# A change to a kernel

A Trainium2 kernel in Tile. Each change is traced through the code before it is run; then its result is given, and at the end why.

## The inputs

From the reference program:

~~~python
D_MODEL = 1024
BATCH = 1
SEQ = 512
DEPTH = 1
GRID_W = 64
N_HEADS = 8
HEAD_DIM = 64
ATTN_WIDTH = N_HEADS * HEAD_DIM
CONV_WIDTH = D_MODEL // 2
CONV_K = 3
WIN_ROWS_MAX = 8
WIN_COLS = 16
Q_COL_BLOCK = 16
KEY_COL_SPAN = 32
D_FF = 4 * D_MODEL
EPS = 1e-6
NEG_INF = -1e30
PROJ_SPLITS = [ATTN_WIDTH, ATTN_WIDTH, ATTN_WIDTH, CONV_WIDTH, CONV_WIDTH, CONV_WIDTH, D_MODEL]
PROJ_WIDTH = 3 * ATTN_WIDTH + 3 * CONV_WIDTH + 2 * D_MODEL
DEPTH_2 = 2
N_A_LAYERS = DEPTH_2 // 2
N_B_LAYERS = DEPTH_2 - N_A_LAYERS
D_FF_2 = 2816
RMS_EPS = 1e-6
RWKV_HEAD = 64
RWKV_HEADS = D_MODEL // RWKV_HEAD
DECAY_LORA = 64
AAA_LORA = 64
GATE_LORA = 128
GN_EPS = 64e-5
ATT_HEAD = 64
Q_HEADS = D_MODEL // ATT_HEAD
KV_HEADS = 4
GROUP = Q_HEADS // KV_HEADS
WINDOW = 128
BLOCK = 128
KV_WIDTH = KV_HEADS * ATT_HEAD
MASK_VALUE = -1e30
_drawn_inputs = setup_inputs
def setup_inputs(seed=0):
    out = dict(first_inputs(seed))
    for name, value in second_inputs(seed + 1).items():
        if name != "x":
            out[name + "_2"] = value
    return out
def setup_inputs(seed=0):
    import zlib
    import numpy as np
    out = dict(_drawn_inputs(seed))
    spreads = {}
    factors = {'q_norm_g': 8.0,
     'k_norm_g': 8.0,
     'rwkv_w1_2': 8.0,
     'rwkv_w2_2': 8.0,
     'rwkv_gn_b_2': 3.492,
     'attn_b_q_2': 8.0}
    for name, (base, spread) in spreads.items():
        noise = np.random.default_rng([zlib.crc32(name.encode()), seed]).standard_normal(out[name].shape)
        drawn = base * np.exp(spread * noise) if base else spread * noise
        out[name] = __import__('jax').numpy.asarray(drawn.astype(out[name].dtype))
    for name, factor in factors.items():
        out[name] = (out[name] * factor).astype(out[name].dtype)
    return out
~~~

## The kernel

This version passes the check below. Parts that the changes do not touch are left out, as marked.

~~~python
import bisect
import heapq
import math
from contextlib import ExitStack
import numpy as np
import concourse.bass as bass
import concourse.tile as tile
from concourse import mybir
from concourse._compat import with_exitstack
F32 = mybir.dt.float32
F32R = mybir.dt.float32r
I32 = mybir.dt.int32
AF = mybir.ActivationFunctionType
ALU = mybir.AluOpType
AX = mybir.AxisListType
PSUM = bass.MemoryType.PSUM
P = 128
T = 512
D = 1024
DC = D // P
NEG = -1e30
NA = 56
WARM = 6
BEFORE = 44
SLACKS = {"gn_task": 6.0, "prep": 2.5, "scan_task": 2.0}
GROUPS = ((0, 7), (7, 15), (15, 22))
BANKS = {"m": 4, "t": 4}
URGENT = {"task": 1000, "gn_task": 1000, "run": 1000}
_VEC = {}
def _vec_layout():
    col = 0
    for name, n in [
        ("norm1_g", 8), ("norm2_g", 8), ("norm_g", 96), ("conv_w", 12), ("qk_g", 2), ("mu", 48),
        ("a0", 8), ("k_a", 8), ("r_k", 8), ("gn_g", 8), ("gn_b", 8), ("kv_norm_g", 8),
        ("b_k", 2), ("b_q", 8), ("b_o", 8),
    ]:
        _VEC[name] = col
        col += n
    return col
NVEC = _vec_layout()
C_ID, C_ONES, C_BONES, C_UBLK, C_MA, C_SWA, C_SEL = 0, 128, 256, 384, 512, 640, 896
NCST = C_SEL + 1
R_KK, R_BV, R_SINK = 0, 1024, 1280
NROW = R_SINK + 16
class _Lane:
    def __init__(self):
        self.s, self.e = [], []
    def place(self, ready, dur):
        s, e = self.s, self.e
        i, t = bisect.bisect_right(e, ready), ready
        if i < len(s) and s[i] <= t:
            t, i = e[i], i + 1
        first, begin = i, t
        while i < len(s) and s[i] - t < dur:
            dur -= s[i] - t
            t, i = e[i], i + 1
        t += dur
        end = t
        if i > first or (first > 0 and e[first - 1] >= begin):
            if first > 0 and e[first - 1] >= begin:
                first -= 1
                begin = s[first]
            end = max(t, e[i - 1])
        s[first:i] = [begin]
        e[first:i] = [end]
        return t
class _Emit:
    SLACK = 1.1
    RINGS = {"wr": 3, "wh": 5, "wl": 5}
    def __init__(self):
        self.now, self.q, self.n, self.inside = 0.0, [], 0, False
        self.seq, self.begun = {}, set()
        self.last = self.hot = 0.0
        self.lanes = {k: _Lane() for k in ("act", "vt", "gp", "hw", "dma")}
        self.w, self.r, self.slot, self.ring, self.banks = {}, {}, {}, {}, {k: [] for k in BANKS}
        self.slots = None
        self.urgent = 0
        self.shape, self.pos = (128, 128), (0, 0)
    @staticmethod
    def keys(ap):
        name = ap.tensor.name
        width = ap.ap[0][0]
        if ap.space == bass.MemoryType.DRAM or width < 512:
            return [name]
        c0 = ap.offset % width
        c1 = c0 + sum((n - 1) * s for s, n in ap.ap[1:])
        return [(name, i) for i in range(c0 * 2 // width, c1 * 2 // width + 1)]
    def ready(self, aps):
        return max((self.w.get(k, 0.0) for ap in aps for k in self.keys(ap)), default=0.0)
    def avail(self, aps):
        return max((self.slot.get(ap.tensor.name, 0.0) if ap.space == PSUM else self.ready([ap]) for ap in aps), default=0.0)
    def new(self, ap, tag):
        name, t = ap.tensor.name, 0.0
        if tag in self.RINGS:
            ring = self.ring.setdefault(tag, [])
            if len(ring) >= self.RINGS[tag]:
                t = self.r.get(ring[-self.RINGS[tag]], 0.0)
            ring.append(name)
        elif tag in BANKS:
            banks = self.banks[tag]
            if len(banks) == BANKS[tag]:
                old = min(banks, key=lambda n: self.r.get(n, 1e9))
                t = self.r.get(old, 0.0)
                banks.remove(old)
            banks.append(name)
        elif tag == "a" and self.slots is not None and self.slots:
            t = heapq.heappop(self.slots)
        self.slot[name] = t
        for k in self.keys(ap):
            self.w[k] = t
    def free(self, tiles, n):
        if self.slots is not None:
            for t in [self.r.get(ap.tensor.name, 0.0) for ap in tiles] + [self.now] * n:
                heapq.heappush(self.slots, t)
    def gate(self, outs, t):
        return max([t] + [self.seq.get(ap.tensor.tag, 0.0) for ap in outs if self.is_new(ap)])
    @staticmethod
    def is_dram(ap):
        return ap.space == bass.MemoryType.DRAM
    def is_new(self, ap):
        return not self.is_dram(ap) and ap.tensor.name not in self.begun
    def begin(self, outs, t):
        for ap in outs:
            if self.is_new(ap):
                self.begun.add(ap.tensor.name)
                self.seq[ap.tensor.tag] = max(self.seq.get(ap.tensor.tag, 0.0), t)
    def done(self, outs, aps, t, lat):
        for ap in aps:
            n = ap.tensor.name
            self.r[n] = max(self.r.get(n, 0.0), t)
        for ap in outs:
            for k in self.keys(ap):
                self.w[k] = max(self.w.get(k, 0.0), t + lat) if self.is_dram(ap) else t + lat
    def op(self, eng, name, outs, ins):
        n = 1
        for d in (ins[0] if name == "tensor_reduce" else outs[0]).shape[1:]:
            n *= d
        small = sum(ap.shape[-1] == 1 for ap in ins[1:] if len(ap.shape) == 2)
        if eng == "act":
            dur = (0.05 if ins[0].space == PSUM else 0.094) + n / 1200.0 + 0.093 * small
        elif eng == "gp":
            dur = 0.14 + n * (0.0021 if name == "tensor_tensor" else 0.0002 if name == "memset" else 0.0035)
        else:
            fast = name == "memset" or (name in ("tensor_scalar", "tensor_copy") and ins[0].space != PSUM)
            dur = 0.07 + n / (1920.0 if fast else 960.0) + 0.06 * (small > 0)
        ready = self.gate(outs, self.ready(outs + ins))
        t = self.lanes[eng].place(ready, dur)
        if self.urgent:
            t = min(t, ready + dur + 0.2)
        self.begin(outs, t - dur)
        self.done(outs, outs + ins, t, 0.1)
    def dma(self, out, in_):
        n = 4
        for d in out.shape:
            n *= d
        t = self.lanes["hw"].place(self.gate([out], self.ready([in_] if self.is_dram(out) else [out, in_])), 0.46)
        self.begin([out], t - 0.46)
        t = self.lanes["dma"].place(t + 0.6, n / 340e3 + 0.05)
        self.done([out], [out, in_], t, 1.4)
    def tile_time(self, out, lhsT, dur):
        rows, cols = (ap.ap[0][1] for ap in (lhsT, out))
        shape = (64 if rows == 64 else 32 if rows <= 32 else 128, 64 if cols == 64 else 32 if cols <= 32 else 128)
        pos = (lhsT.offset // lhsT.ap[0][0], out.offset // out.ap[0][0])
        if shape != self.shape:
            dur += 0.09
        elif pos != self.pos:
            dur *= 0.5
        self.shape, self.pos = shape, pos
        return dur
    def pe(self, out, ins, dur):
        start = max(self.now, self.avail([out] + ins))
        if start > self.last + 2.0:
            self.hot = start
        if start < self.hot + 3.0:
            dur *= 2
        self.now = self.last = start + dur
        self.done([out], ins, self.now, 0.25)
    def spawn(self, gen):
        handle = {"done": False}
        self.n += 1
        heapq.heappush(self.q, (self.now, self.n, gen, handle))
        return handle
    def _one(self):
        due, _, gen, handle = heapq.heappop(self.q)
        self.now = max(self.now, due)
        self.urgent = URGENT.get(gen.__name__, 0)
        try:
            wait = next(gen)
        except StopIteration:
            handle["done"] = True
            return
        finally:
            self.urgent = 0
        if isinstance(wait, float):
            due = self.now + wait
        else:
            due = max(self.now, self.avail(wait) + (SLACKS.get(gen.__name__, self.SLACK) if isinstance(wait, tuple) else 0.0))
        self.n += 1
        heapq.heappush(self.q, (due, self.n, gen, handle))
    def need(self, *aps):
        if self.inside:
            return
        t = self.avail(aps)
        self.inside = True
        while self.q and self.q[0][0] <= max(t, self.now):
            self._one()
        self.inside = False
    def until(self, cond):
        assert not self.inside
        self.inside = True
        while not cond():
            self._one()
        self.inside = False
class _Engine:
    def __init__(self, em, tc, eng, name):
        self.em, self.tc, self.eng, self.name = em, tc, eng, name
    def __getattr__(self, op):
        fn = getattr(self.eng, op)
        def call(*args, **kw):
            named = [("out" if i == 0 else "in", v) for i, v in enumerate(args)] + list(kw.items())
            aps = [(k, v) for k, v in named if isinstance(v, bass.AP)]
            outs = [v for k, v in aps if k in ("out", "accum_out")]
            ins = [v for k, v in aps if k not in ("out", "accum_out")]
            if op == "dma_start":
                self.em.dma(outs[0], ins[0])
            else:
                self.em.op(self.name, op, outs, ins)
            if not self.em.urgent or op == "dma_start":
                return fn(*args, **kw)
            with self.tc.high_priority(offset=self.em.urgent):
                return fn(*args, **kw)
        return call
@with_exitstack
def tile_net(ctx: ExitStack, tc: tile.TileContext, a: dict, out: bass.AP, dbg=None, stop=None):
    nc = tc.nc
    dbg = dbg or {}
    cpool = ctx.enter_context(tc.tile_pool(name="cpool", bufs=1))
    apool = ctx.enter_context(tc.tile_pool(name="apool", bufs=NA))
    wpool = ctx.enter_context(tc.tile_pool(name="wpool", bufs=5))
    spool = ctx.enter_context(tc.tile_pool(name="spool", bufs=24))
    hpool = ctx.enter_context(tc.tile_pool(name="hpool", bufs=8))
    psum = ctx.enter_context(tc.tile_pool(name="psum", bufs=1, space=PSUM))
    dram = ctx.enter_context(tc.tile_pool(name="dram", bufs=1, space=bass.MemoryType.DRAM))
    uid = [0]
    def nm(s):
        uid[0] += 1
        return f"{s}{uid[0]}"
    live, peak = [0], [0]
    def A(dt=F32):
        live[0] += 1
        peak[0] = max(peak[0], live[0])
        t_ = apool.tile([P, T], dt, tag="a", name=nm("a"))
        em.new(t_, "a")
        return t_
    def free(*tiles, n=0):
        live[0] -= len(tiles) + n
        em.free(tiles, n)
    def room(n):
        return live[0] + n <= NA
    def S():
        return spool.tile([P, 64], F32, tag="s", name=nm("s"))
    def H():
        return HX()[:, 0:256]
    def HX():
        return hpool.tile([P, 260], F32, tag="h", name=nm("h"))
    def PS(side=None):
        tag = "t" if (em.inside if side is None else side) else "m"
        t_ = psum.tile([P, T], F32, tag=tag, name=nm(tag), bufs=BANKS[tag])
        em.new(t_, tag)
        return t_
    def dump(name, ap):
        if name in dbg:
            dma(out=dbg[name], in_=ap)
    em = _Emit()
    vt, gp, act = _Engine(em, tc, nc.vector, "vt"), _Engine(em, tc, nc.gpsimd, "gp"), _Engine(em, tc, nc.scalar, "act")
    dma = _Engine(em, tc, nc.sync, "sync").dma_start
    MUL, ADD, SUB, MAX = ALU.mult, ALU.add, ALU.subtract, ALU.max
    HALF = (slice(0, 256), slice(256, 512))
    FULL = slice(0, 512)
    cst = cpool.tile([P, NCST], F32, name="cst")
    vec = cpool.tile([P, NVEC], F32, name="vec")
    row = cpool.tile([P, NROW], F32, name="row")
    ident = cst[:, C_ID : C_ID + 128]
    ones = cst[:, C_ONES : C_ONES + 128]
    onecol = cst[:, C_ONES : C_ONES + 1]
    bones = cst[:, C_BONES : C_BONES + 128]
    ublk = cst[:, C_UBLK : C_UBLK + 128]
    mA = cst[:, C_MA : C_MA + 128]
    swam = cst[:, C_SWA : C_SWA + 256]
    def V(name, i=0):
        c = _VEC[name] + i
        return vec[:, c : c + 1]
    def mm(out_, lhsT, rhs, start=True, stop=True):
        nc.tensor.matmul(out_, lhsT=lhsT, rhs=rhs, start=start, stop=stop)
        n = 1
        for d in rhs.shape[1:]:
            n *= d
        m = lhsT.shape[-1]
        dur = 0.0025 + (max(n, 2 * m if m > 64 else m) if rhs.dtype == F32R else n * 4) / 2400.0
        em.pe(out_, [lhsT, rhs], em.tile_time(out_, lhsT, dur))
    def mm3(ps, sh, sl, mh, ml, start, stop):
        mm(ps, sh, mh, start, False)
        mm(ps, sh, ml, False, False)
        mm(ps, sl, mh, False, stop)
    def transpose(out_, in_):
        nc.tensor.transpose(out_, in_, ident[: in_.shape[0], : in_.shape[0]])
        em.pe(out_, [in_], em.tile_time(out_, in_, 0.11))
    def tt(eng, out_, in0, in1, op):
        eng.tensor_tensor(out=out_, in0=in0, in1=in1, op=op)
    def copy(out_, in_, scale=None):
        if scale is None:
            act.activation(out=out_, in_=in_, func=AF.Copy)
        else:
            act.activation(out=out_, in_=in_, func=AF.Copy, scale=scale)
    def wload(src, n, rows=P, eng=None):
        raw = wpool.tile([P, 1024], F32, tag="wr", name=nm("wr"), bufs=3)
        hi = wpool.tile([P, 1024], F32R, tag="wh", name=nm("wh"))
        lo = wpool.tile([P, 1024], F32R, tag="wl", name=nm("wl"))
        for t_, tag in ((raw, "wr"), (hi, "wh"), (lo, "wl")):
            em.new(t_, tag)
        dma(out=raw[:rows, :n], in_=src)
        copy(hi[:rows, :n], raw[:rows, :n])
        tt(eng or vt, lo[:rows, :n], raw[:rows, :n], hi[:rows, :n].bitcast(F32), SUB)
        return hi, lo
    def split_into(pair, src, cols=FULL, scale=None, eng=None):
        hi, lo = pair[0][:, cols], pair[1][:, cols]
        copy(hi, src, scale)
        if scale is None:
            tt(eng or vt, lo, src, hi.bitcast(F32), SUB)
        else:
            vt.scalar_tensor_tensor(out=lo, in0=src, scalar=scale, in1=hi.bitcast(F32), op0=MUL, op1=SUB)
    def pair():
        return A(F32R), A(F32R)
    def split(src, scale=None, eng=None):
        pr = pair()
        split_into(pr, src, FULL, scale, eng)
        return pr
    def gemm(ps, w, n, ks, xs, cols=FULL, first=None, last=None, eng=None):
        first, last = ks[0] if first is None else first, ks[1] - 1 if last is None else last
        hi, lo = wload(w[n, :, ks[0] * 128 : ks[1] * 128], (ks[1] - ks[0]) * 128, eng=eng)
        for k in range(*ks):
            sl = slice((k - ks[0]) * 128, (k - ks[0] + 1) * 128)
            em.need(ps[:, cols], hi[:, sl], lo[:, sl], xs[k][0][:, cols], xs[k][1][:, cols])
            mm3(ps[:, cols], hi[:, sl], lo[:, sl], xs[k][0][:, cols], xs[k][1][:, cols], k == first, k == last)
    def gemm_head(w, ns, xs, ready):
        pss = [PS() for _ in ns]
        ws = [wload(w[n], 1024) for n in ns]
        for hf in range(2):
            em.until(lambda: ready(hf))
            cols = HALF[hf]
            for k in range(DC):
                sl = slice(k * 128, (k + 1) * 128)
                for ps, (hi, lo) in zip(pss, ws):
                    em.need(ps[:, cols], hi[:, sl], lo[:, sl], xs[k][0][:, cols], xs[k][1][:, cols])
                    mm3(ps[:, cols], hi[:, sl], lo[:, sl], xs[k][0][:, cols], xs[k][1][:, cols], k == 0, k == DC - 1)
        return pss
# ... lines 357 to 370 left out
    def rsqrt_(y, v, tmp):
        vt.tensor_scalar(out=y.bitcast(I32), in0=v.bitcast(I32), scalar1=1, scalar2=None, op0=ALU.logical_shift_right)
        vt.tensor_scalar(out=y.bitcast(I32), in0=y.bitcast(I32), scalar1=-1.0, scalar2=float(0x5F3759DF), op0=MUL, op1=ADD)
        for _ in range(3):
            vt.scalar_tensor_tensor(out=tmp, in0=y, scalar=-0.5, in1=y, op0=MUL, op1=MUL)
            tt(vt, tmp, tmp, v, MUL)
            vt.scalar_tensor_tensor(out=y, in0=tmp, scalar=1.5, in1=y, op0=ADD, op1=MUL)
    class Stat:
        def __init__(self, eps=1e-6, pre=None, post=None):
            self.acc, self.rb, self.s = A(), None, S()
            self.y = self.s[:, 0:4]
            self.first, self.ready = [True, True], [False, False]
            self.eps, self.pre, self.post = eps, pre, post
        def add(self, src, cols=FULL, eng=None):
            hs = [hf for hf in range(2) if cols in (FULL, HALF[hf])]
            if self.first[hs[0]]:
                act.activation(out=self.acc[:, cols], in_=src, func=AF.Square)
                for hf in hs:
                    self.first[hf] = False
            else:
                q = A()
                act.activation(out=q[:, cols], in_=src, func=AF.Square)
                tt(eng or gp, self.acc[:, cols], self.acc[:, cols], q[:, cols], ADD)
                free(q)
        def task(self, hf, bcast=True):
# ... lines 396 to 412 left out
            if bcast:
# ... lines 414 to 417 left out
                ps = PS()
                mm(ps[:, 0:256], ones, d)
                if self.rb is None:
                    self.rb = A()
                copy(self.rb[:, HALF[hf]], ps[:, 0:256])
            self.ready[hf] = True
        def all(self):
            return self.ready[0] and self.ready[1]
    def when(cond, fn):
        def g():
            while not cond():
                yield 0.25
            fn()
        return em.spawn(g())
    def attention(units, depth):
        state = {"next": 0, "busy": 0}
        def run(u):
            yield from u()
            state["busy"] -= 1
        while state["next"] < len(units) or state["busy"]:
            while state["busy"] < depth and state["next"] < len(units):
                em.spawn(run(units[state["next"]]))
                state["next"] += 1
                state["busy"] += 1
            yield 0.1
# ... lines 443 to 446 left out
    for _ in range(WARM):
        mm(ps[:, 0:256], t_[:, 0:128], t_)
    x, xs, wq = [], [], {}
    for c in range(DC):
        x.append(A())
        dma(out=x[c], in_=a["x"][:, c * T : (c + 1) * T])
        if c == 0:
            dma(out=vec, in_=a["vec"])
        for k, n in {0: ((0, 1), (1, 1)), 2: ((2, 2),), 4: ((4, 2),)}.get(c, ()):
            hi, lo = wload(a["w_qkv"][0][:, k * 512 : (k + n) * 512], n * 512)
            for i in range(n):
                wq[k + i] = (hi[:, i * 512 : (i + 1) * 512], lo[:, i * 512 : (i + 1) * 512])
        if c == 0:
            xs.append(split(x[0], V("norm1_g", 0)))
    dma(out=cst, in_=a["cst"])
    xs += [split(x[c], V("norm1_g", c)) for c in range(1, DC)]
    st = Stat()
    for c in range(DC):
        st.add(x[c], eng=vt if c % 2 else gp)
    for hf in range(2):
        em.spawn(st.task(hf))
    y1, y1s = st.y, []
    def squared():
        t_ = S()
        tt(vt, t_[:, 0:4], y1, y1, MUL)
        y1s.append(t_)
    when(st.all, squared)
    def qk_part(part, pss):
        raw, ss = [], S()
        for j in range(4):
# ... lines 477 to 481 left out
            vt.tensor_reduce(out=ss[:, 8 * j : 8 * j + 8], in_=sq.rearrange("p (h d) -> p h d", h=8), axis=AX.X, op=ADD)
        while not y1s:
            yield 0.25
        s2 = S()
        f, tmp, v = s2[:, 0:32], s2[:, 32:64], ss[:, 0:32]
        v3, f3 = (t_.rearrange("p (j h) -> p j h", j=4) for t_ in (v, f))
        tt(vt, v3, v3, y1s[0][:, 0:4].unsqueeze(2).broadcast_to([P, 4, 8]), MUL)
        vt.tensor_scalar(out=v, in0=v, scalar1=1.0 / 64, scalar2=1e-6, op0=MUL, op1=ADD)
        rsqrt_(f, v, tmp)
        vt.scalar_tensor_tensor(out=f3, in0=f3, scalar=0.125 if part == 0 else 1.0,
                                in1=y1.unsqueeze(2).broadcast_to([P, 4, 8]), op0=MUL, op1=MUL)
        for j in range(4):
            t3 = raw[j].rearrange("p (h d) -> p h d", h=8)
            tt(vt, t3, t3, f[:, 8 * j : 8 * j + 8].unsqueeze(2).broadcast_to([P, 8, 64]), MUL)
        for c in range(4):
            ps = PS()
# ... lines 498 to 528 left out
    VAR = (0, 1, 1, 2)
    ya = [None] * 4
    bias_t, po_t = {}, {}
    def na_unit(hp, j):
        HE = [(e, slice(64 * e, 64 * e + 64)) for e in range(2)]
        def unit():
            for hd in (2 * hp, 2 * hp + 1):
                if hd not in bias_t:
                    bias_t[hd] = bias_p.tile([P, 768], F32, tag="bias", name=nm("bias"))
# ... lines 538 to 574 left out
    with tc.tile_pool(name="bpool", bufs=4) as bias_p:
# ... lines 576 to 589 left out
            def tap(o, s, w):
                vt.scalar_tensor_tensor(out=cv[:, o[0] : o[1]], in0=z[:, s[0] : s[1]], scalar=w,
                                        in1=cv[:, o[0] : o[1]], op0=MUL, op1=ADD)
# ... lines 593 to 602 left out
    def rows_first(ap):
        return ap.rearrange("p (c r) -> p r c", r=8)
    def natural(ap):
        return ap.rearrange("p (r c) -> p r c", c=64)
# ... lines 607 to 630 left out
    class Entry:
        def __init__(self, gname=None, gidx=0):
            self.gname, self.gidx = gname, gidx
            self.xs = [pair() for _ in range(DC)] if gname else None
            self.st = Stat()
            self.n = [0, 0]
        def add(self, c, cols=FULL):
            if self.xs:
                split_into(self.xs[c], h[c][:, cols], cols, V(self.gname, self.gidx + c))
            self.st.add(h[c][:, cols], cols)
            for hf in range(2):
                if cols in (FULL, HALF[hf]):
                    self.n[hf] += 1
                    if self.n[hf] == DC:
                        em.spawn(self.st.task(hf))
        def full(self, hf):
            return self.n[hf] == DC
# ... lines 648 to 668 left out
        def mlp_hidden(j, ps):
            r = A()
            act.activation(out=r, in_=ps, func=AF.Relu)
            vt.scalar_tensor_tensor(out=r, in0=ps, scalar=0.0, in1=r, op0=MAX, op1=MUL)
            hid[j] = split(r, eng=gp)
# ... lines 674 to 689 left out
        def mlp_out(n, ps, cols):
            t_ = A()
            tt(vt, t_[:, cols], ps[:, cols], r2[:, cols], MUL)
            tt(vt, h[n][:, cols], t_[:, cols], h[n][:, cols], ADD)
            if gi == 3:
                en2.add(n, cols)
# ... lines 696 to 715 left out
    def post_norm(hf, o, so, gidx, on_h):
        yield from so.task(hf)
        cols = HALF[hf]
        for c in range(DC):
            oc = o[c] if o[c].shape[1] == 256 else o[c][:, cols]
            tt(gp if c % 4 == 3 else vt, oc, oc, so.rb[:, cols], MUL)
            vt.scalar_tensor_tensor(out=h[c][:, cols], in0=oc, scalar=V("norm_g", gidx + c),
                                    in1=h[c][:, cols], op0=MUL, op1=ADD)
            on_h(c, cols)
            if c % 2:
                yield 0.0
    class Finish:
        def __init__(self, h, en):
            self.h, self.en = h, en
            self.o, self.h_t = {}, {}
            em.spawn(self.turn())
        def turn(self):
            for j in range(4):
                while not self.en.full(j // 2):
                    yield 0.25
                for c in range(2):
                    ps, hs = PS(), self.h[4 * c : 4 * c + 4]
                    yield (ps, *hs)
                    for i in range(4):
                        transpose(ps[:, i * 128 : (i + 1) * 128], hs[i][:, j * 128 : (j + 1) * 128])
                    self.h_t[j, c] = A()
                    copy(self.h_t[j, c], ps)
        def group(self, lo_, hi_, hid, halves):
            def x_of(k, j):
                if lo_ == 0:
                    xh, xl, b = *hid[k], j
                else:
                    xh, xl, b = *halves[j // 2][k], j % 2
                return xh[:, b * 128 : (b + 1) * 128], xl[:, b * 128 : (b + 1) * 128]
# ... lines 750 to 764 left out
            def step(k, j):
                (xh, xl), (hi, lo) = x_of(k, j), ws[k]
                em.need(pss[j], xh, xl, hi, lo)
                mm3(pss[j], xh, xl, hi, lo, k == ks[0], k == ks[1] - 1)
            def load(k):
                n = min(2, ks[1] - k)
                hi, lo = wload(a["w_out_t"][c][:, k * 512 : (k + n) * 512], n * 512)
                for i in range(n):
                    ws[k + i] = hi[:, i * 512 : (i + 1) * 512], lo[:, i * 512 : (i + 1) * 512]
# ... lines 774 to 815 left out
    def ffn(layer, i, en, on_h=None, on_last=None):
# ... lines 817 to 825 left out
        for lo_, hi_ in GROUPS:
            hid, waits = {}, []
            def hidden(j, pg, pu):
# ... lines 829 to 834 left out
                def fn():
                    s_ = A()
                    tt(vt, s_, pg, st.rb, MUL)
                    act.activation(out=s_, in_=s_, func=AF.Silu)
                    tt(vt, s_, pu, s_, MUL)
                    if lo_ == 0:
                        split_into(hid[j], s_, eng=gp)
                    else:
                        for hf in range(2):
                            split_into(halves[hf][j], s_[:, HALF[hf]], slice(0, 256), eng=gp)
                if st.all():
                    fn()
                else:
                    waits.append(when(st.all, fn))
            js = list(range(lo_, hi_))
            if lo_ == 0:
# ... lines 851 to 854 left out
            for j in js:
                if j >= 3:
                    em.until(lambda: all(w_["done"] for w_ in waits))
                pg, pu = PS(), PS()
                gemm(pg, w_in, j, (0, 8), en.xs)
# ... lines 860 to 886 left out
    def spill(dst, t_):
        dma(out=dst, in_=t_)
    en_kv, en_f = None, None
    def on_h3(c, cols):
        nonlocal en_kv
        if en_kv is None:
            en_kv = Entry("kv_norm_g")
        en_kv.add(c, cols)
    hsp = dram.tile([DC, P, T], F32, name="hsp")
    lgd, kd_, kkd, vtd, bond = ({(q, j): dram.tile([P, T], F32, name=f"{n_}{q}{j}") for q in range(2) for j in range(4)}
                                for n_ in ("lg", "kt", "kkt", "vt", "bon"))
    rd, ad, gd = ([dram.tile([DC, P, 256], F32, name=f"{n_}{hf}") for hf in range(2)] for n_ in ("rd", "ad", "gd"))
    vd = [dram.tile([256, D], F32, name=f"vd{hf}") for hf in range(2)]
    def fetch(src):
        t_ = A()
        dma(out=t_, in_=src)
        return t_
    def fetch_q(d, q, j):
        t_ = A()
        dma(out=t_.rearrange("p (q t) -> p q t", q=4),
                          in_=d[j // 2][4 * q : 4 * q + 4, :, (j % 2) * 128 : (j % 2 + 1) * 128].rearrange("q p t -> p q t"))
        return t_
    def rwkv(on_h):
        nonlocal h
        live[0] = BEFORE
# ... lines 912 to 914 left out
        R_, W_, K_, V_, A_, G_ = range(6)
        LORA = {W_: ("w1", 64), A_: ("a1", 64), G_: ("g1", 128)}
        ORDER = [(0, K_), (0, W_), (0, A_), (0, R_), (0, V_), (0, G_), (1, K_), (1, W_), (1, A_), (1, R_), (1, V_), (1, G_)]
        LAST_A = [x for x in ORDER if x[0] == 0][-1]
        mixed = {x: [] for x in ORDER}
        made, used, flags = [0], [0], {}
        AHEAD = 8
        EARLY = 10
        MARGIN = [2]
        turn = [0]
        def alt():
            turn[0] += 1
            return gp if turn[0] % 2 else vt
# ... lines 928 to 963 left out
        def mix_task():
            for hf, i in ORDER:
                for c in range(DC):
                    while made[0] >= used[0] + (AHEAD if (hf, i) in ORDER[:4] else 8) or (hf, c) not in ud or not room(MARGIN[0]):
                        yield 0.25
                    mixed[hf, i].append(mix_chunk(i, c, hf))
                    made[0] += i not in LORA or c % 2
                    if hf == 1 and i == ORDER[-1][1]:
                        free(ud[1, c])
                    if hf == 0 and (hf, i) == LAST_A:
                        free(ud[0, c])
                    yield mixed[hf, i][max(c - 2, 0)]
# ... lines 976 to 980 left out
        em.slots = [0.0] * (NA - live[0])
        def take(hf, i, k):
            em.until(lambda: len(mixed[hf, i]) > k)
            return mixed[hf, i][k]
# ... lines 985 to 1000 left out
        def lora1(w, m, hf, i):
            ps = PS()
            for k in range(DC):
                x_ = take(hf, i, k)[0]
                w_ = w[k * m // 512][:, k * m % 512 : k * m % 512 + m]
                em.need(ps[:m, HW], w_, x_)
                mm(ps[:m, HW], w_, x_, k == 0, k == DC - 1)
                if k % 2:
                    used[0] += 1
                    free(x_)
            mixed[hf, i] = None
            return ps
        def kkrow(wh):
            return row[:, R_KK + 512 * wh : R_KK + 512 * wh + 512]
# ... lines 1015 to 1070 left out
        def load_raw(src, n, rows=P):
            ts = [A() for _ in range(0, n, 512)]
            for i, t_ in enumerate(ts):
                dma(out=t_[:rows, :], in_=src[:, 512 * i : 512 * i + 512])
            return ts
        def lora2(hf, w, rows, mid, done_):
            ws = load_raw(a[w], 1024, rows)
            for n in range(DC):
                p2 = PS()
                w_ = ws[n // 4][0:rows, (n % 4) * 128 : (n % 4 + 1) * 128]
                yield (p2, w_, mid)
                mm(p2[:, HW], w_, mid[0:rows, :])
                done_(n, p2)
            free(*ws)
        def a_task(hf, ps):
            x_ = A()
            mid = x_[:, HW]
            copy(mid[0:64, :], ps[0:64, HW])
            def fin(n, p2):
                t_ = H()
                act.activation(out=t_, in_=p2[:, HW], func=AF.Sigmoid, bias=V("a0", n))
                spill(ad[hf][n], t_)
            yield from lora2(hf, "a2", 64, mid, fin)
            free(x_)
            flags["a", hf] = True
        def g_task(hf, ps):
            x_ = A()
            mid = x_[:, HW]
            act.activation(out=mid, in_=ps[:, HW], func=AF.Sigmoid)
            def fin(n, p2):
                t_ = H()
                copy(t_, p2[:, HW])
                spill(gd[hf][n], t_)
            yield from lora2(hf, "g2", 128, mid, fin)
            free(x_)
            flags["g", hf] = True
# ... lines 1107 to 1123 left out
        E, ARB, BKN, TT, PC, F = {}, {}, {}, {}, {}, {}
        done = {"prep": -1, "scan": [-1, -1], "z": [-1, -1]}
        fsc = [dram.tile([2, 32, 1024], F32, name=f"fsc{j}") for j in range(4)]
        xsc = [dram.tile([2, 8, 128, 64], F32, name=f"xsc{j}") for j in range(4)]
# ... lines 1128 to 1133 left out
        def prep(q, j):
# ... lines 1135 to 1153 left out
            def tv(t_, pr, c, x0=0, x1=64):
                return t_.rearrange("p (q c t) -> p q c t", q=4, c=2)[pr, :, c, x0:x1]
# ... lines 1156 to 1159 left out
            for c in range(2):
# ... lines 1161 to 1176 left out
                for p in range(4):
                    for e in range(2):
                        pr = slice(64 * e, 64 * e + 64)
                        mm(pas[e][:, p * 128 : (p + 1) * 128], bk[pr, p * 128 : (p + 1) * 128], E[q, e, cg][pr, p * 128 : (p + 1) * 128])
                for e in range(2):
                    pr, qr = slice(64 * e, 64 * e + 64), slice(64 - 64 * e, 128 - 64 * e)
                    ee = E[q, e, cg]
                    p4 = pas[e].rearrange("p (q f) -> p q f", q=4)
                    copy(f4[pr, c], p4[pr, :, 0:64])
                    tt(vt, rb4[pr, c], p4[pr, :, 64:128], mA[pr, 64:128].unsqueeze(1).broadcast_to([64, 4, 64]), MUL)
                    tt(vt, ee.rearrange("p (q f) -> p q f", q=4)[qr], p4[qr], mA[qr].unsqueeze(1).broadcast_to([64, 4, 128]), MUL)
                pn = PS()
                for p in range(4):
# ... lines 1190 to 1204 left out
            free(r_, k2)
            prepped[0] += 1
            if prepped[0] % 2 == 0:
                em.spawn(inverse(j))
            em.spawn(bonus(q, j, rk))
        def bonus(q, j, rk):
            while not flags.get(("v", j // 2, q)):
                yield 0.3
            vT = fetch(vtd[q, j])
            yield [vT, rk]
            pbn = PS()
            yield (pbn, rk)
            mm(pbn, bones, rk)
            tt(vt, vT, pbn, vT, MUL)
            spill(bond[q, j], vT)
            free(vT, rk)
        def inverse(j):
            at = ipool.tile([P, 1024], F32, tag="iat", name=nm("iat"))
            X = A()
            for w in range(2):
                dma(out=at[64 * w : 64 * w + 64, :], in_=fsc[j].rearrange("b u f -> (b u) f"))
            gp.memset(X, 0.0)
            for w in range(2):
                gp.memset(X[64 * w : 64 * w + 64, w:T:34], 1.0)
            yield [at, X]
            X4, A4 = X.rearrange("u (k i) -> u k i", i=32), at.rearrange("u (k i) -> u k i", k=32)
            for i in range(31):
                m, r = 31 - i, i // 2 + 1
                sh = [P, r, m]
                tmp = H()
                o = tmp[:, 0 : r * m].rearrange("u (k i) -> u k i", i=m)
                xo = X4[:, 0:r, i + 1 : 32]
                tt(gp, o, X4[:, 0:r, i : i + 1].broadcast_to(sh), A4[:, i : i + 1, i + 1 : 32].broadcast_to(sh), MUL)
                tt(gp, xo, xo, o, ADD)
                if i % 2:
                    yield [xo,]
            xd = xsc[j].rearrange("q u (e b k w) (c i) -> b w c (q u e) k i", e=2, b=2, w=2, c=2)
            for w in range(2):
                for b in range(2):
                    p0 = 64 * w + 32 * b
                    dma(out=xd[b, w, b], in_=X4[p0 : p0 + 32])
            free(X)
            tiles = []
            for q in range(2):
                t_ = A()
                dma(out=t_.rearrange("p (u i) -> p u i", u=8), in_=xsc[j][q].rearrange("u p i -> p u i"))
                tiles.append(t_)
            RA, RB = ([slice(64 * e + o_, 64 * e + o_ + 32) for e in range(2)] for o_ in (0, 32))
            UE = [(u, e, slice(u * 32, u * 32 + 32)) for u in range(8) for e in range(2)]
            for q in range(2):
                t_, f = tiles[q], F.pop((q, j))
                t8 = t_.rearrange("p (u i) -> p u i", u=8)
                pt = PS()
                yield (pt, t_)
                for u, e, cs in UE:
                    mm(pt[RA[e], cs], t8[RA[e], u, 0:32], ident[RA[e], RA[e]])
                t11 = H()
                for e in range(2):
                    copy(t11[RA[e], :], pt[RA[e], 0:256])
                pg = PS()
                yield (pg, t11)
                for u, e, cs in UE:
                    mm(pg[RB[e], cs], f[RA[e], u * 64 + 32 : u * 64 + 64], t11[RA[e], cs])
                g_ = H()
                for e in range(2):
                    copy(g_[RB[e], :], pg[RB[e], 0:256])
                pw = PS()
                yield (pw, g_)
                for u, e, cs in UE:
                    mm(pw[RA[e], cs], g_[RB[e], cs], t8[RB[e], u, 32:64])
                for e in range(2):
                    copy(t8[RA[e], :, 32:64], pw[RA[e], 0:256].rearrange("p (u i) -> p u i", u=8))
                TT[q, j] = t_
                free(f)
        prepped, scanned = [0], [0]
        def prep_task():
            for n in range(8):
                j, q = n // 2, n % 2
                hf = j // 2
                while not all(flags.get(n_) for n_ in (("k", hf, q), ("lg", hf), ("a", hf), ("r", hf, q))):
                    yield 0.3
                while n >= prepped[0] + 2 or not room(12):
                    yield 0.3
                em.spawn(prep(q, j))
                yield 0.3
        zq = {}
        def gn_task(q, j, py):
            while ("g", j // 2) not in flags:
                yield 0.3
            bon, gg = fetch(bond[q, j]), fetch_q(gd, q, j)
# ... lines 1295 to 1302 left out
            vt.tensor_scalar(out=mean, in0=mean, scalar1=1.0 / 64, scalar2=None, op0=MUL)
            tt(gp, y3, y3, mean.unsqueeze(2).broadcast_to([P, 8, 64]), SUB)
            sq = A()
            act.activation(out=sq, in_=yn, func=AF.Square)
            vt.tensor_reduce(out=v, in_=sq.rearrange("p (h d) -> p h d", h=8), axis=AX.X, op=ADD)
            vt.tensor_scalar(out=v, in0=v, scalar1=1.0 / 64, scalar2=64e-5, op0=MUL, op1=ADD)
            rsqrt_(f, v, tmp)
            tt(gp, y3, y3, f.unsqueeze(2).broadcast_to([P, 8, 64]), MUL)
            pt = PS()
            yield (pt, yn)
# ... lines 1313 to 1332 left out
        Y = {}
        def scan_task(q):
            snat = py = None
            def SV():
                return ipool.tile([P, T], F32, tag="sv", name=nm("sv"), bufs=7)
# ... lines 1338 to 1399 left out
                def yo(e, p):
                    return py[e][par * 64 : par * 64 + 64, p * 64 : p * 64 + 64]
# ... lines 1402 to 1436 left out
        def post(hf, o, hs, so):
            yield from so.task(hf)
            for c in range(DC):
                tt(gp if c % 4 == 3 else vt, o[c], o[c], so.rb[:, HALF[hf]], MUL)
                vt.scalar_tensor_tensor(out=hs[c], in0=o[c], scalar=V("norm_g", 24 + c), in1=hs[c], op0=MUL, op1=ADD)
                dma(out=hs1[c, :, HALF[hf]], in_=hs[c])
                hv[hf].add(c, hs[c])
                if c % 2:
                    free(o[c], hs[c])
                    yield 0.0
# ... lines 1447 to 1505 left out
    hs1 = dram.tile([DC, P, T], F32, name="hs1")
    HW = slice(0, 256)
    class Half:
        def __init__(self, st, hf, gidx):
            self.st, self.hf, self.gidx, self.xs = st, hf, gidx, []
        def add(self, c, src):
            x_ = A(F32R)
            self.xs.append((x_[:, HW], x_[:, 256:512]))
            split_into(self.xs[c], src, HW, V("norm_g", self.gidx + c))
            self.st.add(src, HALF[self.hf])
            if self.full():
                em.spawn(self.st.task(self.hf))
        def full(self):
            return len(self.xs) == DC
# ... lines 1520 to 1524 left out
        o, hid, tiles = ([], []), ({}, {}), []
# ... lines 1526 to 1536 left out
            def hidden(hf, ps):
                def fn():
                    s_, x_ = H(), A(F32R)
                    tt(vt, s_, ps[:, HW], st.rb[:, HALF[hf]], MUL)
                    act.activation(out=s_, in_=s_, func=AF.Silu)
                    tt(vt, s_, ps[:, 256:512], s_, MUL)
                    hid[hf][j] = (x_[:, HW], x_[:, 256:512])
                    split_into(hid[hf][j], s_, HW, eng=gp)
                return when(lambda: st.ready[hf], fn)
# ... lines 1546 to 1559 left out
        def group_in(gi, hfs):
            ws = []
            for j in range(*groups[gi]):
                ws += rows_in(j, hfs)
                if len(ws) > 2:
                    em.until(lambda: all(w_["done"] for w_ in ws[:-2]))
                yield None
            em.until(lambda: all(w_["done"] for w_ in ws))
# ... lines 1568 to 1584 left out
    with tc.tile_pool(name="ipool", bufs=1) as ipool:
        mixing = rwkv(on_h3)
        ffn(0, 0, en, en_r.add, on_last=lambda: next(mixing))
        for _ in mixing:
# ... lines 1589 to 1592 left out
    kvpool = ctx.enter_context(tc.tile_pool(name="kvpool", bufs=1))
# ... lines 1594 to 1607 left out
    for n in range(2):
# ... lines 1609 to 1611 left out
        for e in range(2):
# ... lines 1613 to 1615 left out
            kd.append(tuple(kvpool.tile([P, T], F32R, name=nm("kd")) for _ in range(2)))
            split_into(kd[-1], d)
    for j in range(4):
        t_ = kvpool.tile([P, 256], F32, name=nm("vsh"))
# ... lines 1620 to 1623 left out
    def on_h4(c, cols):
        nonlocal en_a
        if en_a is None:
            en_a = Entry("norm_g", 48 + 16)
        en_a.add(c, cols)
# ... lines 1629 to 1636 left out
    HP = (slice(0, 64), slice(64, 128))
    def q_out(n, ps):
        def fn():
            t_, lo = A(), A(F32R)
            tt(vt, t_, ps, en_a.st.rb, MUL)
            act.activation(out=t_, in_=t_, func=AF.Identity, scale=0.125, bias=bq[:, n : n + 1])
            qts[n] = pair()
            for e in range(2):
                hi = qts[n][e][HP[e], :]
                copy(hi, t_[HP[e], :])
                tt(gp, lo[HP[e], :], t_[HP[e], :], hi.bitcast(F32), SUB)
                dma(out=qts[n][e][HP[1 - e], :].bitcast(F32), in_=lo[HP[e], :].bitcast(F32))
            q_ready[n] = True
# ... lines 1650 to 1726 left out
    same = (i[:, None] // 64) == (i[None, :] // 64)
# ... lines 1728 to 1750 left out
def _wt(w):
    k, n = w.shape
    return np.ascontiguousarray(w.reshape(k // 128, 128, n // 128, 128).transpose(2, 1, 0, 3).reshape(n // 128, 128, k))
def _wn(w, ncol=512):
    k, n = w.shape
    return np.ascontiguousarray(w.reshape(k // 128, 128, n // ncol, ncol).transpose(2, 1, 0, 3).reshape(n // ncol, 128, -1))
def _cols(v):
    return v.reshape(-1, 128).T
# ... lines 1759 to 1765 left out
    def put(name, arr):
        c = _cols(arr)
        vec[:, _VEC[name] : _VEC[name] + c.shape[1]] = c
# ... lines 1769 to 1817 left out
def unpack(o):
    return np.ascontiguousarray(o.reshape(P, 4, D).transpose(1, 0, 2).reshape(1, T, D))
def kernel(**inputs):
# ... lines 1821 to 1825 left out
    arrays, aps = {}, {}
    for name, arr in packed.items():
        arrays[f"in_{name}_dram"] = arr
        aps[name] = nc.dram_tensor(f"in_{name}_dram", arr.shape, F32, kind="ExternalInput").ap()
    out = nc.dram_tensor("out_0_dram", (P, DC * T), F32, kind="ExternalOutput").ap()
# ... lines 1831 to 1835 left out
~~~

## The check

Each version is built for the chip and then run in the instruction-level simulator with its race detector on. The run must end, and the outputs must be finite and agree with the reference within bounds. A version can fail by a data race, a semaphore race, a deadlock, NaN or inf, wrong values, a read of memory that it has not written, or a refusal by the build. The simulator fills memory that was never written with NaN and refuses most reads of bytes that still belong to an earlier tile. Tile gives a tile its slot at its first write; tiles of one tag take their slots in the order in which the code first writes them, while other ready work may be reordered; a deadlock over slots is found when the kernel is built.

## Change 1, to the kernel above

~~~diff
--- before.py
+++ after.py
@@ -21,6 +21,7 @@
 NEG = -1e30
 NA = 56
 WARM = 6
+WARMED = 40.0
 BEFORE = 44
 SLACKS = {"gn_task": 6.0, "prep": 2.5, "scan_task": 2.0}
 GROUPS = ((0, 7), (7, 15), (15, 22))
@@ -76,6 +77,7 @@
         self.slots = None
         self.urgent = 0
         self.shape, self.pos = (128, 128), (0, 0)
+        self.filler, self.bank, self.opened = None, None, set()
     @staticmethod
     def keys(ap):
         name = ap.tensor.name
@@ -137,18 +139,19 @@
             n *= d
         small = sum(ap.shape[-1] == 1 for ap in ins[1:] if len(ap.shape) == 2)
         if eng == "act":
-            dur = (0.05 if ins[0].space == PSUM else 0.094) + n / 1200.0 + 0.093 * small
+            dur = (0.05 if ins[0].space == PSUM else 0.094) + max(n, 32) / 1200.0 + 0.093 * small
         elif eng == "gp":
-            dur = 0.14 + n * (0.0021 if name == "tensor_tensor" else 0.0002 if name == "memset" else 0.0035)
+            dur = 0.2 + n * (0.0026 if name == "tensor_tensor" else 0.0002 if name == "memset" else 0.0035)
         else:
             fast = name == "memset" or (name in ("tensor_scalar", "tensor_copy") and ins[0].space != PSUM)
-            dur = 0.07 + n / (1920.0 if fast else 960.0) + 0.06 * (small > 0)
+            slow = n < 1024 and not fast and all(ap.space != PSUM for ap in outs + ins)
+            dur = max(0.12, 0.07 + n / (1920.0 if fast else 560.0 if slow and len(ins) > 2 else 780.0 if slow else 960.0) + 0.06 * (small > 0))
         ready = self.gate(outs, self.ready(outs + ins))
         t = self.lanes[eng].place(ready, dur)
         if self.urgent:
             t = min(t, ready + dur + 0.2)
         self.begin(outs, t - dur)
-        self.done(outs, outs + ins, t, 0.1)
+        self.done(outs, outs + ins, t, 0.2)
     def dma(self, out, in_):
         n = 4
         for d in out.shape:
@@ -174,14 +177,22 @@
         if start < self.hot + 3.0:
             dur *= 2
         self.now = self.last = start + dur
+        self.opened.add((out.tensor.name, out.offset))
         self.done([out], ins, self.now, 0.25)
+    def fill(self, ap, until):
+        ap = ap if ap is not None else self.bank
+        if self.filler is None or ap is None or self.now < WARMED:
+            return
+        while until - self.now > 0.25 and self.slot.get(ap.tensor.name, 0.0) <= self.now:
+            self.filler(ap, (ap.tensor.name, ap.offset) not in self.opened)
     def spawn(self, gen):
         handle = {"done": False}
         self.n += 1
-        heapq.heappush(self.q, (self.now, self.n, gen, handle))
+        heapq.heappush(self.q, (self.now, self.n, gen, handle, None))
         return handle
     def _one(self):
-        due, _, gen, handle = heapq.heappop(self.q)
+        due, _, gen, handle, bank = heapq.heappop(self.q)
+        self.fill(bank, due)
         self.now = max(self.now, due)
         self.urgent = URGENT.get(gen.__name__, 0)
         try:
@@ -195,16 +206,21 @@
             due = self.now + wait
         else:
             due = max(self.now, self.avail(wait) + (SLACKS.get(gen.__name__, self.SLACK) if isinstance(wait, tuple) else 0.0))
+        bank = None
+        if isinstance(wait, tuple):
+            bank = next((ap for ap in wait if ap.space == PSUM and len(ap.shape) == 2), None)
         self.n += 1
-        heapq.heappush(self.q, (due, self.n, gen, handle))
+        heapq.heappush(self.q, (due, self.n, gen, handle, bank))
     def need(self, *aps):
         if self.inside:
             return
         t = self.avail(aps)
         self.inside = True
+        self.bank = aps[0] if aps[0].space == PSUM else None
         while self.q and self.q[0][0] <= max(t, self.now):
             self._one()
-        self.inside = False
+        self.fill(None, t)
+        self.inside, self.bank = False, None
     def until(self, cond):
         assert not self.inside
         self.inside = True
@@ -296,15 +312,20 @@
         for d in rhs.shape[1:]:
             n *= d
         m = lhsT.shape[-1]
-        dur = 0.0025 + (max(n, 2 * m if m > 64 else m) if rhs.dtype == F32R else n * 4) / 2400.0
+        dur = 0.0134 * (1 if rhs.dtype == F32R else 2) + (max(n, 2 * m if m > 64 else m) if rhs.dtype == F32R else n * 4) / 2400.0
         em.pe(out_, [lhsT, rhs], em.tile_time(out_, lhsT, dur))
+    def zero_product(out_, start):
+        n = min(128, out_.shape[-1])
+        mm(out_[:, 0:n], cst[:, C_SEL : C_SEL + 1].broadcast_to([P, out_.shape[0]]), ones[:, 0:n], start, start)
+        if start:
+            em.opened.discard((out_.tensor.name, out_.offset))
     def mm3(ps, sh, sl, mh, ml, start, stop):
         mm(ps, sh, mh, start, False)
         mm(ps, sh, ml, False, False)
         mm(ps, sl, mh, False, stop)
     def transpose(out_, in_):
         nc.tensor.transpose(out_, in_, ident[: in_.shape[0], : in_.shape[0]])
-        em.pe(out_, [in_], em.tile_time(out_, in_, 0.11))
+        em.pe(out_, [in_], em.tile_time(out_, in_, 0.22))
     def tt(eng, out_, in0, in1, op):
         eng.tensor_tensor(out=out_, in0=in0, in1=in1, op=op)
     def copy(out_, in_, scale=None):
@@ -459,6 +480,7 @@
         if c == 0:
             xs.append(split(x[0], V("norm1_g", 0)))
     dma(out=cst, in_=a["cst"])
+    em.filler = zero_product
     xs += [split(x[c], V("norm1_g", c)) for c in range(1, DC)]
     st = Stat()
     for c in range(DC):
@@ -1219,6 +1241,8 @@
             spill(bond[q, j], vT)
             free(vT, rk)
         def inverse(j):
+            while inverted[0] < j:
+                yield 0.3
             at = ipool.tile([P, 1024], F32, tag="iat", name=nm("iat"))
             X = A()
             for w in range(2):
@@ -1238,6 +1262,7 @@
                 tt(gp, xo, xo, o, ADD)
                 if i % 2:
                     yield [xo,]
+            inverted[0] += 1
             xd = xsc[j].rearrange("q u (e b k w) (c i) -> b w c (q u e) k i", e=2, b=2, w=2, c=2)
             for w in range(2):
                 for b in range(2):
@@ -1276,7 +1301,7 @@
                     copy(t8[RA[e], :, 32:64], pw[RA[e], 0:256].rearrange("p (u i) -> p u i", u=8))
                 TT[q, j] = t_
                 free(f)
-        prepped, scanned = [0], [0]
+        prepped, scanned, inverted = [0], [0], [0]
         def prep_task():
             for n in range(8):
                 j, q = n // 2, n % 2
~~~

### Trace

1. The hunks, in order.
 - `WARMED = 40.0` is a new constant.
 - `_Emit` gains `filler`, `bank` and `opened`.
 - The `op` cost constants change, and the latency passed to `done` goes from 0.1 to 0.2. These are model numbers only.
 - `pe` records `(out.tensor.name, out.offset)`. `fill` issues filler products.
 - `spawn` and `_one` carry a fifth heap field `bank`. `need` sets `self.bank` and fills up to `t`.
 - `mm` and `transpose` model times change.
 - `zero_product` writes the first up to 128 columns of a PSUM operand, from `cst` column 896 (stationary) and `ones` (moving).
 - `em.filler = zero_product` is set after the `cst` DMA.
 - `inverse` waits on `inverted[0] < j` and later increments it. The list is created beside `prepped`.

2. Does the heap still unpack? Both pushes give five fields: `(self.now, self.n, gen, handle, None)` and `(due, self.n, gen, handle, bank)`. The pop takes five. `self.n` is unique, so comparison never reaches `gen`. No other push is printed.

3. Is the filler operand legal, and written?
 - `cst` has `NCST = 897` columns, so `896:897` is the last one and is in bounds.
 - `.broadcast_to([P, out_.shape[0]])` gives an access pattern of 128 partitions and a free step of 0. Dim 0 still steps one row, which is what the Trainium skill asks of a compute operand.
 - The moving operand is `ones[:, 0:n]`, n at most 128, F32 like the stationary one. The output lies within one bank.
 - `em.keys` computes c0 = c1 = 896, and `tile_time` reads 128 rows from `ap[0][1]`.
 - `dma(out=cst, in_=a["cst"])` precedes the assignment of `filler`, and Tile orders the PE read behind that DMA.

4. Is column 896 zero? The values come from `_consts`, which is left out. Every other block of `cst` has an alias in `tile_net` (`ident`, `ones`, `bones`, `ublk`, `mA`, `swam`); no printed line reads `C_SEL`. If the column were nonzero, accumulating fillers would corrupt sums. No printed line shows that, so it stays an open risk.

5. Does an accumulating filler keep the sum? Take `gemm` with ks = (0, 8).
 - At k = 0, offset (ps, 0) is not in `opened`, so a filler is `mm(..., start=True, stop=True)`. `em.pe` adds the key, then `em.opened.discard` removes it, so a second filler also starts. The real `mm3` then has `k == first` and starts again, overwriting the zeros.
 - At k = 4 the key is present. The filler has start False and stop False, and adds 0 where the bits are set by the first product.
 - At k = 7 the fillers come before the last `mm3`; none follows it through this `need`.
 - Full-width and half-width operands both have at least 128 columns, so the filler stays inside them.

6. Does a starting filler clear another group's bits? The Trainium skill's PSUM page says a first matmul clears bits over the whole 2 KiB bank in the quadrants written.
 - In `gemm_head`, half 0 runs k = 0..7 to the end before half 1, and each `ps` has its own bank. A filler at half 1 (offset 256) clears bits of finished columns 0:256. Data stays and nothing more is added there. This closes.
 - `lora1` has one group, `ps[:m, HW]`, and the filler uses 64 or 128 output partitions to match.
 - `rows_in` places gate and up halves in one bank and is partly left out. Two groups open at once with ordinary starts would already break each other there; the exact flags are unseen.

7. Can a filler hit a bank in which several products have ended? After the transposes of `Finish.turn`, bits of columns 0:128 are cleared by later starts, so a non-starting filler would overwrite them with 0. That needs a second tuple yield of the same bank. In `turn`, `yield (ps, *hs)` comes once, before the transposes. In `inverse`, `(pt, t_)`, `(pg, t11)` and `(pw, g_)` each name a fresh bank. `bonus` and `lora2` do likewise. Yields in `scan_task`, `na_unit` and `sw_unit` are left out or partly so. In printed code a PSUM tile in a tuple is waited on through `avail`, which uses its slot time, so it marks a bank about to be written.

8. Does early first writing of a bank alter slot order?
 - In `_one`, the task's bank is filled immediately before `next(gen)` runs that task, so its "t" order is kept.
 - With no task bank, the fill goes to `self.bank`, the bank that the main program is about to write, ahead of side tasks. Main alone first writes "m" tiles in these paths, so order within that tag holds.
 - Could the slot's previous reader be still unemitted? `fill` tests `self.slot.get(...) <= self.now`, yet `new` gives 0.0 when no read of the old tile is recorded. Then a filler could be traced ahead of the `st.task` product that its slot's release needs.
 - For `ffn`, `em.until(lambda: all(w_["done"] for w_ in waits))` runs before `PS()` once j >= 3, so those reads are recorded. `group_in` has a similar wait. For j < 3 the loop skips that wait, and the lines under `if lo_ == 0:` are left out.
 - `until` asserts it is outside and `need` has reset `self.bank = None`, so no main bank is filled during it.

9. Does `fill` end? Each filler adds at least about 0.0268 + 512/2400 = 0.24 to `now` (halved when only the position changes, still positive). The condition `until - self.now > 0.25` therefore fails in time.

10. Does the `inverse` gate stop anything for ever? For j = 0, `0 < 0` is false. It runs 31 trips and sets `inverted` to 1. For j = 1 the gate then opens; j = 3 opens after three increments. The increment precedes the DMAs, and nothing before it waits on a later `inverse`. Spawn order follows `prepped % 2`: `prep_task` admits n only while n < prepped + 2, so q = 0, 1 of one j are started ahead of the next j. The gate precedes the allocations of `iat` and `X`, so a waiting task holds neither. All closure names exist before a generator runs.

11. Do changed times break ordering? They move emission order; Tile adds the waits. Fillers sharing a bank with ACT or DVE readers are ordered by Tile's same-bank tracking. A shifted order could pack `apool` differently, but `room(12)` and `MARGIN` still gate the new tiles.

12. Weighing. No printed line gives a certain failure. The riskiest new access is the non-starting filler into an open bank, closed by the `opened` key set in `pe` and by one fresh bank per tuple yield. Remaining risks are zeroed columns in hidden units (F) and a slot cycle after the reordering (D). The forecast is that it passes.

Verdict before the run: it passes the check (chance of passing: 63 in 100).

### Result

The version passed the check. It also gave the right result on a Trainium2 chip.

## Why change 1 passed

A near version deadlocked:

~~~text
DeadlockException: Deadlock detected!
Tile iat1849_10383 (needed by I-10385, InstDMACopy from kernel.py::244) is waiting for a slot of tag 'iat' of pool 'ipool' (bufs=1); all of that tag's slots are held by iat1724_9923.
Tile m1918_10662 (needed by I-10696, InstMatmult from kernel.py::309) is waiting for a slot of tag 'm' of pool 'psum' (bufs=4); all of that tag's slots are held by m1783_10151, m1784_10152, m1785_10153, m1786_10154.
Tile wh2153_11891 (needed by I-11894, InstActivation from kernel.py::244) is waiting for a slot of tag 'wh' of pool 'wpool' (bufs=5); all of that tag's slots are held by wh2007_11059, wh2100_11587, wh2107_11633, wh2125_11745, wh2141_11836.
[cut]
~~~

From that version to this one:

~~~diff
--- before.py
+++ after.py
@@ -140,10 +140,11 @@
         small = sum(ap.shape[-1] == 1 for ap in ins[1:] if len(ap.shape) == 2)
         if eng == "act":
-            dur = (0.05 if ins[0].space == PSUM else 0.094) + n / 1200.0 + 0.093 * small
+            dur = (0.05 if ins[0].space == PSUM else 0.094) + max(n, 32) / 1200.0 + 0.093 * small
         elif eng == "gp":
-            dur = 0.14 + n * (0.0021 if name == "tensor_tensor" else 0.0002 if name == "memset" else 0.0035)
+            dur = 0.2 + n * (0.0026 if name == "tensor_tensor" else 0.0002 if name == "memset" else 0.0035)
         else:
             fast = name == "memset" or (name in ("tensor_scalar", "tensor_copy") and ins[0].space != PSUM)
-            dur = 0.07 + n / (1920.0 if fast else 960.0) + 0.06 * (small > 0)
+            slow = n < 1024 and not fast and all(ap.space != PSUM for ap in outs + ins)
+            dur = max(0.12, 0.07 + n / (1920.0 if fast else 560.0 if slow and len(ins) > 2 else 780.0 if slow else 960.0) + 0.06 * (small > 0))
         ready = self.gate(outs, self.ready(outs + ins))
         t = self.lanes[eng].place(ready, dur)
@@ -151,5 +152,5 @@
             t = min(t, ready + dur + 0.2)
         self.begin(outs, t - dur)
-        self.done(outs, outs + ins, t, 0.1)
+        self.done(outs, outs + ins, t, 0.2)
     def dma(self, out, in_):
         n = 4
@@ -1241,4 +1242,6 @@
             free(vT, rk)
         def inverse(j):
+            while inverted[0] < j:
+                yield 0.3
             at = ipool.tile([P, 1024], F32, tag="iat", name=nm("iat"))
             X = A()
@@ -1260,4 +1263,5 @@
                 if i % 2:
                     yield [xo,]
+            inverted[0] += 1
             xd = xsc[j].rearrange("q u (e b k w) (c i) -> b w c (q u e) k i", e=2, b=2, w=2, c=2)
             for w in range(2):
@@ -1298,5 +1302,5 @@
                 TT[q, j] = t_
                 free(f)
-        prepped, scanned = [0], [0]
+        prepped, scanned, inverted = [0], [0], [0]
         def prep_task():
             for n in range(8):
~~~

Most exposed is tag `iat`: `inverse` takes `at` from `ipool`, opened with `bufs=1`, so each `inverse` needs the single slot the one before it holds.

`yield [xo,]` lets tasks interleave. Without a gate, a later `inverse` can trace its `iat` load before an earlier one has traced its remaining reads of `A4`.

Now `while inverted[0] < j: yield 0.3` stands before the tile, and `inverted[0] += 1` after all 31 trips. Every read of the old `iat` is thus traced before the next `iat` is first written, so none of the reads that its release waits for is traced after that write.

The near version lacks those lines. Its message says `iat1849_10383` waits for the slot held by `iat1724_9923`; likely two inverses overlapped. The `m` and `wh` waits belong to the same reported stall. How they join it is not shown; the message is cut and does not print the chain.

The kernel before the change has no gate either. Likely its emission order kept the inverses apart; no printed line enforces that. The fillers of this change move the model's clock. The two versions also differ in the `op` cost numbers and the latency given to `done`, which move emission order too; the gate alone on the near version is not run.

That `iat` has one slot comes from the code's `bufs=1` and the message; that the slot is held until the tile's last reader is how Tile releases a tile. The near version gives no program for a chip.

The trace in hindsight. The forecast was right. Step 10 came nearest: the gate precedes the allocations and a waiting task holds neither `iat` nor `X`. It never named the single `iat` slot as the thing protected.

False in step 4: "no printed line reads `C_SEL`"; `NCST = C_SEL + 1` and `zero_product` both do.
False in step 10: "The increment precedes the DMAs"; the two loads of `at` come before it, only the `xd` stores and later ones follow.

Step 10 also showed only that preps start in order, not that they finish so. `prep` is partly left out.

Steps 4, 6, 7 and 8 leaned on left-out lines. The pass settles, for this build, the doubts over column 896, the hidden yields and a slot cycle; the right result on the chip supports the values there.

To carry over. When a change shifts the emission order of interleaved tasks, check each tag with `bufs=1`: where reads of the old tile can come to depend on work traced after the next tile's first write, trace all of them before that write, by a line and not by timing.
